# A change to a kernel

A Trainium2 kernel in Tile. Each change is traced through the code before it is run; then its result is given, and at the end why.

## The inputs

From the reference program:

~~~python
D_MODEL = 1024
BATCH = 1
SEQ = 1024
DEPTH = 2
PLE_DIM = 256
ROPE_THETA = 500000.0
MAX_POS_OFFSET = 4096
A_HEAD_DIM = 64
A_HEADS = D_MODEL // (2 * A_HEAD_DIM)
A_ROT = A_HEAD_DIM // 4
A_PATTERNS = ((128, 1), (512, 4), (2048, 16))
B_HEADS = D_MODEL // 128
B_Q_LORA = 3 * D_MODEL // 8
B_KV_LORA = D_MODEL // 4
B_NOPE = 64
B_ROPE = 32
B_V = 64
C_HEAD_DIM = 64
C_HEADS = D_MODEL // (2 * C_HEAD_DIM)
C_ROT = C_HEAD_DIM // 4
D_FF = 256 * math.ceil(8 * D_MODEL / 3 / 256)
CONV_WIDTH = 3
Q_BLOCK = 128
LN_EPS = 1e-5
RMS_EPS = 1e-6
NEG_INF = -1e30
N_AB = (DEPTH + 1) // 2
N_C = DEPTH // 2
ALPHA = (2 * DEPTH) ** 0.25
BETA = (8 * DEPTH) ** -0.25
A_WIDTH = A_HEADS * A_HEAD_DIM
AB_IN = 3 * A_WIDTH + B_Q_LORA + B_KV_LORA + B_ROPE
AB_MIX = A_WIDTH + B_HEADS * B_V
C_QK = C_HEADS * 2 * C_HEAD_DIM
C_MIX = C_HEADS * 2 * C_HEAD_DIM
kernel_name = "hybrid_dilated_mla_diff_encoder"
~~~

The reference program's inputs, by name, type and shape:

~~~text
x: float32 [1, 1024, 1024]
p: float32 [2, 1, 1024, 256]
positions: int32 [1, 1024]
ab_w_in: float32 [1, 1024, 2208]
ab_q_norm: float32 [1, 384]
ab_w_q_up: float32 [1, 384, 768]
ab_kv_norm: float32 [1, 256]
ab_w_kv_up: float32 [1, 256, 1024]
ab_w_out: float32 [1, 1024, 1024]
c_w_qkv: float32 [1, 1024, 3072]
c_lambda: float32 [1, 4, 64]
c_subln: float32 [1, 128]
c_w_out: float32 [1, 1024, 1024]
ln_mix_g: float32 [2, 1024]
ln_mix_b: float32 [2, 1024]
ffn_w_gate: float32 [2, 1024, 2816]
ffn_w_up: float32 [2, 1024, 2816]
ffn_conv_w: float32 [2, 3, 2816]
ffn_conv_b: float32 [2, 2816]
ffn_w_down: float32 [2, 2816, 1024]
ln_ffn_g: float32 [2, 1024]
ln_ffn_b: float32 [2, 1024]
ple_w_gate: float32 [2, 1024, 1024]
ple_w_proj: float32 [2, 256, 1024]
~~~

## The kernel

This version passes the check below.

~~~python
import math
from contextlib import ExitStack
import concourse.bass as bass
import concourse.tile as tile
from concourse import bass_utils, mybir
from concourse._compat import with_exitstack
F32 = mybir.dt.float32
F32R = mybir.dt.float32r
I32 = mybir.dt.int32
AF = mybir.ActivationFunctionType
ALU = mybir.AluOpType
AX = mybir.AxisListType
P = 128
NT = 8
NK = 8
NF = 22
ALPHA = 4.0 ** 0.25
LN_EPS = 1e-5
RMS_EPS = 1e-6
B_SCALE = 96.0 ** -0.5
LAM_INIT = 0.8 - 0.6 * math.exp(-0.3)
N_UNITS = 36
GRP = 2
@with_exitstack
def tile_hybrid_encoder(
    ctx: ExitStack,
    tc: tile.TileContext,
    x_in: bass.AP,
    xT_in: bass.AP,
    pT_in: bass.AP,
    pos: bass.AP,
    invf: bass.AP,
    ident_in: bass.AP,
    mask_in: bass.AP,
    w_a: bass.AP,
    w_cq: bass.AP,
    w_ckv: bass.AP,
    w_qup: bass.AP,
    w_kvup: bass.AP,
    gain_b: bass.AP,
    w_abo: bass.AP,
    w_c: bass.AP,
    lam_in: bass.AP,
    subln: bass.AP,
    w_co: bass.AP,
    ln_mg: bass.AP,
    ln_mb: bass.AP,
    ln_fg: bass.AP,
    ln_fb: bass.AP,
    w_gate: bass.AP,
    w_up: bass.AP,
    conv: bass.AP,
    w_down: bass.AP,
    w_ple: bass.AP,
    w_pp: bass.AP,
    out: bass.AP,
):
    nc = tc.nc
    cp = ctx.enter_context(tc.tile_pool(name="cp", bufs=1))
    sm = ctx.enter_context(tc.tile_pool(name="sm", bufs=6))
    up = ctx.enter_context(tc.tile_pool(name="up", bufs=N_UNITS))
    ps = ctx.enter_context(tc.tile_pool(name="ps", bufs=2, space=bass.MemoryType.PSUM))
    dr = ctx.enter_context(tc.tile_pool(name="dr", bufs=1, space=bass.MemoryType.DRAM))
    count = [0]
    def nm(s):
        count[0] += 1
        return f"{s}_{count[0]}"
    def unit(s, shape, dt=F32):
        return up.tile(shape, dt, tag="u", name=nm(s))
    def runit(s, shape):
        return unit(s, shape, F32R)
    class Region:
        def __init__(self, kb):
            self.cm = tc.tile_pool(name=nm("rg"), bufs=8 if kb == 3 else 6)
            self.pool = self.cm.__enter__()
        def tile(self, s, shape, dt=F32R):
            return self.pool.tile(shape, dt, tag="r", name=nm(s))
        def raw(self, s, shape):
            return self.pool.tile(shape, F32, tag="raw", name=nm(s), bufs=2)
        def close(self):
            self.cm.__exit__(None, None, None)
    region = [None]
    def new_region(kb):
        if region[0] is not None:
            region[0].close()
        region[0] = Region(kb)
    def rtile(s, shape, dt=F32R):
        return region[0].tile(s, shape, dt)
    def small(s, shape, dt=F32, bufs=6):
        return sm.tile(shape, dt, tag=s, name=nm(s), bufs=bufs)
    def mid1(s, shape, dt=F32, tag="nat"):
        return sm.tile(shape, dt, tag=tag, name=nm(s), bufs=3 if tag == "nat" else 2)
    def mid2(s, shape, dt=F32):
        return sm.tile(shape, dt, tag="mid2", name=nm(s), bufs=4)
    def big(s, shape, dt=F32):
        return sm.tile(shape, dt, tag="big", name=nm(s), bufs=1)
    def bank(s):
        return ps.tile([P, 512], F32, tag="b", name=nm(s), bufs=4)
    def banks2(s):
        return ps.tile([P, 1024], F32, tag="s", name=nm(s), bufs=2)
    def f32(ap):
        return ap.bitcast(F32)
    def blocks(ap):
        return ap.rearrange("p (k q) -> p k q", q=P)
    def tk(t):
        return slice((t % 4) * P, (t % 4) * P + P)
    def pool_copy(o, i):
        nc.gpsimd.tensor_scalar(o, i, 1.0, 1.0, op0=ALU.mult, op1=ALU.mult)
    def lo_part(lo, src, hi):
        nc.vector.tensor_tensor(lo, src, f32(hi), op=ALU.subtract)
    def split(raw, h, l, hi=None, lo=None):
        if hi is nc.scalar:
            nc.scalar.copy(h, raw)
        else:
            pool_copy(h, raw)
        (lo or nc.vector).tensor_tensor(l, raw, f32(h), op=ALU.subtract)
    def load_split(dram, shape, s, make=runit, hi=None, lo=None):
        r = region[0].raw(s + "r", shape)
        nc.sync.dma_start(out=r, in_=dram)
        h, l = make(s + "h", shape), make(s + "l", shape)
        split(r, h, l, hi, lo)
        return h, l
    def mm3(o, lh, ll, rh, rl, start, stop):
        nc.tensor.matmul(o, lhsT=lh, rhs=rh, start=start, stop=False)
        nc.tensor.matmul(o, lhsT=lh, rhs=rl, start=False, stop=False)
        nc.tensor.matmul(o, lhsT=ll, rhs=rh, start=False, stop=stop)
    def transpose(o, i):
        nc.tensor.transpose(o, in_=i, identity=ident)
    ident = cp.tile([P, P], F32, name="ident")
    nc.sync.dma_start(out=ident, in_=ident_in)
    ones = cp.tile([P, P], F32, name="ones")
    nc.vector.memset(ones, 1.0)
    mhalf = cp.tile([P, 1], F32, name="mhalf")
    nc.vector.memset(mhalf, -0.5)
    eps_ln = cp.tile([P, 1], F32, name="eps_ln")
    nc.vector.memset(eps_ln, LN_EPS)
    C2a = cp.tile([P, NT, 16], F32, name="C2a")
    S2a = cp.tile([P, NT, 16], F32, name="S2a")
    C2b = cp.tile([P, NT, 32], F32, name="C2b")
    S2b = cp.tile([P, NT, 32], F32, name="S2b")
    def rope_tables():
        shp = [P, NT, 24]
        post = cp.tile([P, NT], I32, name="post")
        nc.sync.dma_start(out=post, in_=pos)
        posf = cp.tile([P, NT], F32, name="posf")
        nc.vector.tensor_copy(posf, post)
        iv = cp.tile([P, 24], F32, name="iv")
        nc.sync.dma_start(out=iv, in_=invf.partition_broadcast(P))
        ang = mid1("ang", shp)
        nc.vector.tensor_tensor(
            ang, posf.unsqueeze(2).to_broadcast(shp), iv.unsqueeze(1).to_broadcast(shp), op=ALU.mult
        )
        two_pi = 2.0 * math.pi
        big_c = 12582912.0
        c1 = 6.28125
        c2 = 1.9350051879882812e-3
        c3 = two_pi - c1 - c2
        res = []
        for quarter, shift in ((0.0, 0.0), (0.25, math.pi / 2)):
            k = mid2("k", shp)
            r = mid1("r", shp)
            nc.vector.tensor_scalar(k, ang, 1.0 / two_pi, quarter, op0=ALU.mult, op1=ALU.add)
            nc.vector.tensor_scalar(k, k, big_c, None, op0=ALU.add)
            nc.vector.tensor_scalar(k, k, big_c, None, op0=ALU.subtract)
            for j, c in enumerate((c1, c2, c3)):
                nc.vector.scalar_tensor_tensor(r, k, -c, r if j else ang, op0=ALU.mult, op1=ALU.add)
            if shift:
                nc.vector.tensor_scalar(r, r, shift, None, op0=ALU.add)
            nc.vector.tensor_scalar(r, r, 3.1415925, -3.1415925, op0=ALU.min, op1=ALU.max)
            nc.scalar.activation(r, r, AF.Sin)
            res.append(r)
        sn, cs = res
        for half in range(2):
            nc.vector.tensor_copy(C2a[:, :, half * 8:half * 8 + 8], cs[:, :, 0:8])
            nc.vector.tensor_copy(C2b[:, :, half * 16:half * 16 + 16], cs[:, :, 8:24])
        nc.vector.tensor_scalar(S2a[:, :, 0:8], sn[:, :, 0:8], -1.0, None, op0=ALU.mult)
        nc.vector.tensor_copy(S2a[:, :, 8:16], sn[:, :, 0:8])
        nc.vector.tensor_scalar(S2b[:, :, 0:16], sn[:, :, 8:24], -1.0, None, op0=ALU.mult)
        nc.vector.tensor_copy(S2b[:, :, 16:32], sn[:, :, 8:24])
    def rope(src, dst, c2, s2, n, half):
        shp = [P, n, 2 * half]
        t1 = small("rope1", shp, bufs=2)
        t2 = small("rope2", shp, bufs=2)
        cb = c2.unsqueeze(1).to_broadcast(shp)
        sb = s2.unsqueeze(1).to_broadcast(shp)
        eng = nc.gpsimd
        eng.tensor_tensor(t1, src, cb, op=ALU.mult)
        eng.tensor_tensor(t2[:, :, 0:half], src[:, :, half:2 * half], sb[:, :, 0:half], op=ALU.mult)
        eng.tensor_tensor(t2[:, :, half:2 * half], src[:, :, 0:half], sb[:, :, half:2 * half], op=ALU.mult)
        if len(dst.shape) == 4:
            shp = [P, n, dst.shape[2], 2 * half]
            eng.tensor_tensor(dst, t1.unsqueeze(2).to_broadcast(shp), t2.unsqueeze(2).to_broadcast(shp), op=ALU.add)
        else:
            eng.tensor_tensor(dst, t1, t2, op=ALU.add)
    convt = cp.tile([P, 2, NF, 4], F32, name="convt")
    gain = cp.tile([P, 5], F32, name="gain")
    sub = cp.tile([P, 1], F32, name="sub")
    lam2 = cp.tile([P, 2], F32, name="lam2")
    neglam = cp.tile([P, 1], F32, name="neglam")
    def constants():
        nc.sync.dma_start(out=convt, in_=conv)
        nc.sync.dma_start(out=gain, in_=gain_b)
        nc.sync.dma_start(out=sub, in_=subln)
        nc.vector.tensor_scalar(sub, sub, 1.0 - LAM_INIT, None, op0=ALU.mult)
        lamt = mid1("lamt", [P, 4, 64])
        nc.sync.dma_start(out=lamt, in_=lam_in.partition_broadcast(P))
        for i in range(2):
            nc.vector.tensor_tensor(lamt[:, 2 * i, :], lamt[:, 2 * i, :], lamt[:, 2 * i + 1, :], op=ALU.mult)
            nc.vector.tensor_reduce(out=lam2[:, i:i + 1], in_=lamt[:, 2 * i, :], axis=AX.X, op=ALU.add)
        nc.scalar.activation(lam2, lam2, AF.Exp)
        nc.vector.tensor_tensor(neglam, lam2[:, 1:2], lam2[:, 0:1], op=ALU.subtract)
        nc.vector.tensor_scalar(neglam, neglam, LAM_INIT, None, op0=ALU.subtract)
    mix = [dr.tile([NK, P, 1024], F32, name=f"mix{i}") for i in range(2)]
    xres = dr.tile([NT, P, 1024], F32, name="xres")
    def transposed(xn, put):
        for b in range(2):
            pt = blocks(bank("xt"))
            for j in range(4):
                k = 4 * b + j
                transpose(pt[:, j, :], xn[:, k * P:(k + 1) * P])
            put(b, pt)
    class XTok:
        def __init__(self):
            self.h, self.l = [None] * NT, [None] * NT
        def put(self, t, xn):
            self.h[t] = runit("xth", [P, NK, P])
            self.l[t] = runit("xtl", [P, NK, P])
            def put(b, pt):
                h, l = self.h[t][:, 4 * b:4 * b + 4, :], self.l[t][:, 4 * b:4 * b + 4, :]
                nc.scalar.copy(h, pt)
                lo_part(l, pt, h)
            transposed(xn, put)
        def load(self, t):
            self.raw = unit("x0r", [P, NK, P])
            nc.sync.dma_start(out=self.raw, in_=xT_in[t])
        def split(self, t):
            self.h[t], self.l[t] = runit("xth", [P, NK, P]), runit("xtl", [P, NK, P])
            nc.scalar.copy(self.h[t], self.raw)
            lo_part(self.l[t], self.raw, self.h[t])
        def tok(self, k, t):
            return self.h[t][:, k, :], self.l[t][:, k, :]
    class XHalf:
        def __init__(self):
            self.h, self.l = [None] * 2, [None] * 2
        def put(self, t, xn):
            hf = t // 4
            if t % 4 == 0:
                self.h[hf] = [runit("xhh", [P, 2, 512]) for _ in range(4)]
                self.l[hf] = [runit("xhl", [P, 2, 512]) for _ in range(4)]
            def put(b, pt):
                for j in range(2):
                    h = self.h[hf][2 * b + j][:, :, tk(t)]
                    l = self.l[hf][2 * b + j][:, :, tk(t)]
                    nc.scalar.copy(h, pt[:, 2 * j:2 * j + 2, :])
                    lo_part(l, pt[:, 2 * j:2 * j + 2, :], h)
            transposed(xn, put)
        def half(self, k, hf):
            return self.h[hf][k // 2][:, k % 2, :], self.l[hf][k // 2][:, k % 2, :]
    class PT:
        def __init__(self):
            self.h = [runit("pth", [P, 4, 256]) for _ in range(2)]
            self.l = [runit("ptl", [P, 4, 256]) for _ in range(2)]
        def put(self, t, pr):
            sl = slice((t % 2) * P, (t % 2) * P + P)
            def put(b, pt):
                nc.scalar.copy(self.h[b][:, :, sl], pt)
                lo_part(self.l[b][:, :, sl], pt, self.h[b][:, :, sl])
            transposed(pr, put)
        def at(self, k):
            return self.h[k // 4][:, k % 4, :], self.l[k // 4][:, k % 4, :]
    def exp_rows(dst, s, negmax, l):
        nc.scalar.activation(dst, s, AF.Exp, bias=negmax, scale=1.0, accum_out=l)
    def av_pair(vat, odd, pt, oT, q4):
        po = bank("av")[:, 0:256]
        for k in range(NK):
            h, l = pt.at(k)
            nc.tensor.matmul(po, lhsT=vat(k), rhs=h, start=k == 0, stop=False)
            nc.tensor.matmul(po, lhsT=vat(k), rhs=l, start=False, stop=k == NK - 1)
        m, c = (slice(64, 128), slice(0, 64)) if odd else (slice(0, 64), slice(64, 128))
        tmp = mid1("avt", [P, 256], tag="avt")
        nc.scalar.copy(tmp[m, :], po[c, :])
        nc.vector.tensor_tensor(oT[m, q4 * 256:q4 * 256 + 256], po[m, :], tmp[m, :], op=ALU.add)
    def pipeline(items, fill):
        n = len(items)
        items[0].prep()
        items[1].prep()
        items[0].a()
        pending = None
        for i in range(n):
            if i + 2 < n:
                items[i + 2].prep()
            if i + 1 < n:
                items[i + 1].a()
            fill(i)
            if pending is not None:
                pending.c()
                pending = None
            items[i].b()
            if items[i].t % 2 == 1:
                pending = items[i]
        pending.c()
    def spread(steps, first, last):
        n = max(1, last - first + 1)
        state = [0]
        def fill(i):
            want = len(steps) if i >= last else (max(0, i - first + 1) * len(steps)) // n
            while state[0] < want:
                steps[state[0]]()
                state[0] += 1
        return fill
    class Block64:
        def __init__(self, xt, wdram, is_a):
            self.xt, self.wdram, self.is_a = xt, wdram, is_a
            self.ks, self.v, self.q = [None] * 2, [None] * 2, None
            self.nat = {}
            self.qt = {}
        def load(self):
            self.w = [load_split(self.wdram[:, 2 * i:2 * i + 2, :], [P, 2, 384], "w", rtile, lo=nc.gpsimd) for i in range(4)]
        def steps(self):
            out = []
            for t in range(NT):
                out.append(lambda t=t: self.project(t))
            out.append(lambda: self.keys(NT - 2))
            out.append(lambda: self.keys(NT - 1))
            return out
        def project(self, t):
            hf = t // 4
            if t % 4 == 0:
                self.ks[hf] = runit("ks", [P, 2, 512])
                self.v[hf] = runit("v", [P, 4, 256])
                if hf == 0:
                    self.q = unit("q", [P, NT, 2, 64])
            pp = bank("pp")
            for k in range(NK):
                xh, xl = self.xt.tok(k, t)
                wh, wl = self.w[k // 2]
                mm3(pp[:, 0:384], xh, xl, wh[:, k % 2, :], wl[:, k % 2, :], k == 0, k == NK - 1)
            if t > 1:
                self.keys(t - 2)
            nat = mid1("nat", [P, 4, 64])
            nc.scalar.copy(nat, pp[:, 0:256].rearrange("p (j d) -> p j d", j=4))
            vt = self.v[hf][:, t % 4, :]
            if self.is_a:
                psv = pp[:, 256:384].rearrange("p (j d) -> p j d", j=2)
                vh = vt.rearrange("p (b d) -> p b d", d=64)[:, 0::3, :]
                vl = vt[:, 64:192].rearrange("p (b d) -> p b d", d=64)
            else:
                psv, vh, vl = pp[:, 256:384], vt[:, 0:128], vt[:, 128:256]
            nc.scalar.copy(vh, psv)
            lo_part(vl, psv, vh)
            rope(nat[:, :, 0:16], nat[:, :, 0:16], C2a[:, t, :], S2a[:, t, :], 4, 8)
            pool_copy(self.q[:, t], nat[:, 0:2, :])
            self.nat[t] = nat
        def keys(self, t):
            nat = self.nat.pop(t)
            pt = bank("kt")[:, 0:P]
            transpose(pt, nat[:, 2:4, :].rearrange("p j d -> p (j d)"))
            for j in range(2):
                h, l = (slice(0, 64), slice(64, 128)) if j == 0 else (slice(64, 128), slice(0, 64))
                ks = self.ks[t // 4][:, j, tk(t)]
                nc.scalar.copy(ks[h], pt[h])
                lo_part(ks[l], pt[h], ks[h])
        def query(self, t, js):
            n = len(js)
            q2 = mid1("q2", [P, n, 2, 64], tag="q2")
            pool_copy(q2, self.q[:, t, js[0]:js[0] + n, :].unsqueeze(2).to_broadcast([P, n, 2, 64]))
            pt = blocks(bank("qt"))
            for i in range(n):
                transpose(pt[:, i, :], q2[:, i].rearrange("p a d -> p (a d)"))
            qt = mid2("qt", [P, 2, n, P], F32R)
            nc.scalar.activation(qt[:, 0], pt[:, 0:n, :], AF.Copy, scale=0.125)
            nc.vector.scalar_tensor_tensor(qt[:, 1], pt[:, 0:n, :], 0.125, f32(qt[:, 0]), op0=ALU.mult, op1=ALU.subtract)
            return qt
        def scores(self, qt, i, j):
            s = banks2("s")
            for kh in range(2):
                for hl in range(2):
                    nc.tensor.matmul(s[:, kh * 512:kh * 512 + 512], lhsT=qt[:, hl, i, :], rhs=self.ks[kh][:, j, :],
                                     start=hl == 0, stop=hl == 1)
            return s
    class ItemA:
        def __init__(self, blk, j, t, mask, st):
            self.blk, self.j, self.t, self.mask, self.st = blk, j, t, mask, st
        def prep(self):
            self.qt = self.blk.query(self.t, [self.j])
        def a(self):
            s = self.blk.scores(self.qt, 0, self.j)
            nmx, l, mx, r = (small(x, [P, 1]) for x in ("nmx", "l", "mx", "r"))
            off = 896 - P * self.t
            e = unit("e", [P, 1024])
            nc.vector.tensor_tensor_reduce(out=e, in0=s, in1=self.mask[:, off:off + 1024], scale=1.0, scalar=-3e38,
                                           op0=ALU.add, op1=ALU.max, accum_out=mx)
            nc.vector.tensor_scalar(nmx, mx, -1.0, None, op0=ALU.mult)
            exp_rows(e, e, nmx, l)
            nc.vector.reciprocal(r, l)
            nc.gpsimd.tensor_scalar(e, e, r, 1.0, op0=ALU.mult, op1=ALU.mult)
            self.e = e
        def b(self):
            if self.t % 2 == 0:
                self.st["pt"] = PT()
            self.st["pt"].put(self.t, self.e)
            self.pt = self.st["pt"]
        def c(self):
            if self.j == 0 and self.t == 1:
                self.st["oT"] = unit("oT", [P, 1024])
            oT = self.st["oT"]
            av_pair(lambda k: self.blk.v[k // 4][:, k % 4, self.j * P:(self.j + 1) * P], self.j == 1, self.pt, oT,
                    self.t // 2)
            if self.j == 1 and self.t == NT - 1:
                self.st["sink"](oT)
    class BlockB:
        def __init__(self, cT, group, pair):
            self.cT, self.g, self.pr = cT, group, pair
            self.k = [None] * 2
            self.v = [None] * 2
            self.nat = {}
        def steps(self):
            out = []
            if self.pr % 2 == 0:
                out += [self.g.load] + [lambda t=t: self.g.project(t) for t in range(NT)]
            out.append(self.load)
            out += [lambda t=t: self.project(t) for t in range(NT)]
            out.append(lambda: self.keys(NT - 1))
            return out
        def load(self):
            self.w = self.cT.gain_split(w_kvup[self.pr], [P, 2, 256], 3, "wk")
        def project(self, t):
            hf = t // 4
            if t % 4 == 0:
                self.k[hf] = (runit("kh", [96, 2, 512]), runit("kl", [96, 2, 512]))
                self.v[hf] = runit("v", [P, 4, 256])
            pk = bank("pk")
            for k in range(2):
                ch, cl = self.cT.tok(3 + k, t)
                mm3(pk[:, 0:256], ch, cl, self.w[k][0], self.w[k][1], k == 0, k == 1)
            if t:
                self.keys(t - 1)
            rkv = self.cT.rkv[:, t:t + 1]
            nat = mid1("natk", [P, 2, 96])
            nc.scalar.activation(nat[:, :, 0:64], pk[:, 0:128].rearrange("p (j d) -> p j d", j=2), AF.Copy, scale=rkv)
            pool_copy(nat[:, :, 64:96], self.cT.kpe[:, t, :].unsqueeze(1).to_broadcast([P, 2, 32]))
            psv = pk[:, 128:256].rearrange("p (j d) -> p j d", j=2)
            vt = self.v[hf][:, t % 4, :]
            vh = vt.rearrange("p (b d) -> p b d", d=64)[:, 0::3, :]
            vl = vt[:, 64:192].rearrange("p (b d) -> p b d", d=64)
            nc.scalar.activation(vh, psv, AF.Copy, scale=rkv)
            nc.vector.scalar_tensor_tensor(vl, psv, rkv, f32(vh), op0=ALU.mult, op1=ALU.subtract)
            self.nat[t] = nat
        def keys(self, t):
            nat = self.nat.pop(t)
            pt = blocks(bank("kt"))
            for j in range(2):
                transpose(pt[0:96, j, :], nat[:, j, :])
            h, l = (x[:, :, tk(t)] for x in self.k[t // 4])
            nc.scalar.copy(h, pt[0:96, 0:2, :])
            lo_part(l, pt[0:96, 0:2, :], h)
    class GroupB:
        def __init__(self, cT, g):
            self.cT, self.g = cT, g
            self.q = [None] * 4
        def load(self):
            self.w = (self.cT.gain_split(w_qup[self.g, :, 0:2, :], [P, 2, 384], 0, "wq")
                      + self.cT.gain_split(w_qup[self.g, :, 2:3, :], [P, 1, 384], 2, "wq"))
        def project(self, t):
            if t % 2 == 0:
                self.q[t // 2] = unit("q", [P, 2, 4, 96])
            pq = bank("pq")
            for k in range(3):
                ch, cl = self.cT.tok(k, t)
                mm3(pq[:, 0:384], ch, cl, self.w[k][0], self.w[k][1], k == 0, k == 2)
            q = self.q[t // 2][:, t % 2]
            nc.scalar.activation(q, pq[:, 0:384].rearrange("p (h d) -> p h d", h=4), AF.Copy,
                                 scale=self.cT.rq[:, t:t + 1])
            rope(q[:, :, 64:96], q[:, :, 64:96], C2b[:, t, :], S2b[:, t, :], 4, 16)
    class ItemB:
        def __init__(self, blk, j, t, st):
            self.blk, self.j, self.t, self.st = blk, j, t, st
        def prep(self):
            t = self.t
            pt = bank("qt")[0:96, 0:P]
            transpose(pt, self.blk.g.q[t // 2][:, t % 2, 2 * (self.blk.pr % 2) + self.j, :])
            qt = mid2("qt", [96, 2, P], F32R)
            nc.scalar.copy(qt[:, 0], pt)
            lo_part(qt[:, 1], pt, qt[:, 0])
            self.qt = qt
        def a(self):
            s = banks2("s")
            for kh in range(2):
                h, l = self.blk.k[kh]
                mm3(s[:, kh * 512:kh * 512 + 512], self.qt[:, 0], self.qt[:, 1], h[:, self.j, :], l[:, self.j, :],
                    True, True)
            nmx, l, r = (small(x, [P, 1]) for x in ("nmx", "l", "r"))
            nc.vector.tensor_reduce(out=nmx, in_=s, axis=AX.X, op=ALU.max, negate=True)
            e = unit("e", [P, 1024])
            exp_rows(e, s, nmx, l)
            nc.vector.reciprocal(r, l)
            nc.gpsimd.tensor_scalar(e, e, r, 1.0, op0=ALU.mult, op1=ALU.mult)
            self.e = e
        b = ItemA.b
        c = ItemA.c
    class Latent:
        def __init__(self, xt):
            self.xt = xt
            self.rq = cp.tile([P, NT], F32, name="rq")
            self.rkv = cp.tile([P, NT], F32, name="rkv")
            self.kpe = region[0].pool.tile([P, NT, 32], F32, tag="kpe", name="kpe", bufs=1)
            self.cq, self.ckv = [None] * 4, [None] * 2
            self.late = None
        def gain_split(self, dram, shape, k0, s):
            r = region[0].raw(s + "r", shape)
            nc.sync.dma_start(out=r, in_=dram)
            h, l = rtile(s + "h", shape), rtile(s + "l", shape)
            for k in range(shape[1]):
                gk = gain[:, k0 + k:k0 + k + 1]
                nc.gpsimd.tensor_scalar(h[:, k, :], r[:, k, :], gk, 1.0, op0=ALU.mult, op1=ALU.mult)
                nc.vector.scalar_tensor_tensor(l[:, k, :], r[:, k, :], gk, f32(h[:, k, :]), op0=ALU.mult, op1=ALU.subtract)
            return [(h[:, k, :], l[:, k, :]) for k in range(shape[1])]
        def tok(self, k, t):
            if k < 3:
                return tuple(x[:, t % 2, k, :] for x in self.cq[t // 2])
            return tuple(x[:, t % 4, k - 3, :] for x in self.ckv[t // 4])
        def load(self, n, dram):
            self.w = [load_split(dram[:, 2 * i:2 * i + 2, :], [P, 2, n], "wb", rtile) for i in range(4)]
        def steps(self):
            out = [lambda: self.load(384, w_cq)]
            out += [lambda t=t: self.project(t, 384) for t in range(NT)]
            out += [lambda: self.load(288, w_ckv)]
            out += [lambda t=t: self.project(t, 288) for t in range(NT)]
            out += [self.turn]
            return out
        def project(self, t, n):
            isq = n == 384
            width, kk = (384, 3) if isq else (256, 2)
            per = 2 if isq else 4
            store = self.cq if isq else self.ckv
            if t % per == 0:
                store[t // per] = (runit("ch", [P, per, kk, P]), runit("cl", [P, per, kk, P]))
            pp = bank("pb")
            for k in range(NK):
                xh, xl = self.xt.tok(k, t)
                wh, wl = self.w[k // 2]
                mm3(pp[:, 0:n], xh, xl, wh[:, k % 2, :], wl[:, k % 2, :], k == 0, k == NK - 1)
            self.turn()
            nb = mid2("nb", [P, 384])
            ss = small("ss", [P, 1])
            nc.scalar.copy(nb[:, 0:n], pp[:, 0:n])
            junk = mid2("junk", [P, 384])
            nc.scalar.activation(junk[:, 0:width], nb[:, 0:width], AF.Square, accum_out=ss)
            nc.gpsimd.tensor_scalar(ss, ss, 1.0 / width, RMS_EPS, op0=ALU.mult, op1=ALU.add)
            if isq:
                nc.gpsimd.tensor_tensor(ss, ss, mhalf, op=ALU.pow)
                nc.gpsimd.tensor_scalar(self.rq[:, t:t + 1], ss, B_SCALE, 1.0, op0=ALU.mult, op1=ALU.mult)
            else:
                nc.gpsimd.tensor_tensor(self.rkv[:, t:t + 1], ss, mhalf, op=ALU.pow)
                rope(nb[:, 256:288].unsqueeze(1), self.kpe[:, t:t + 1, :], C2b[:, t, :], S2b[:, t, :], 1, 16)
            self.late = nb, kk, [x[:, t % per] for x in store[t // per]]
        def turn(self):
            if self.late is None:
                return
            nb, kk, (h, l) = self.late
            self.late = None
            pt = blocks(bank("ct"))
            for j in range(kk):
                transpose(pt[:, j, :], nb[:, j * P:(j + 1) * P])
            nc.scalar.copy(h, pt[:, 0:kk, :])
            lo_part(l, pt[:, 0:kk, :], h)
    class ItemC:
        def __init__(self, blk, t, st):
            self.blk, self.t, self.st = blk, t, st
        def prep(self):
            self.qt = self.blk.query(self.t, [0, 1])
        def a(self):
            l = small("l2", [P, 2])
            es = []
            for j in range(2):
                s = self.blk.scores(self.qt, j, j)
                nmx = small("nmx", [P, 1])
                nc.vector.tensor_reduce(out=nmx, in_=s, axis=AX.X, op=ALU.max, negate=True)
                e = unit("e", [P, 1024])
                exp_rows(e, s, nmx, l[:, j:j + 1])
                es.append(e)
            r = small("r2", [P, 2])
            nc.vector.reciprocal(r, l)
            nc.vector.tensor_tensor(r[:, 1:2], r[:, 1:2], neglam, op=ALU.mult)
            nc.gpsimd.tensor_scalar(es[0], es[0], r[:, 0:1], 1.0, op0=ALU.mult, op1=ALU.mult)
            nc.vector.scalar_tensor_tensor(es[0], es[1], r[:, 1:2], es[0], op0=ALU.mult, op1=ALU.add)
            self.e = es[0]
        b = ItemA.b
        def c(self):
            oT = self.st["oT"]
            po = bank("av")[:, 0:256]
            for k in range(NK):
                h, l = self.pt.at(k)
                vk = self.blk.v[k // 4][:, k % 4, :]
                mm3(po, vk[:, 0:128], vk[:, 128:256], h, l, k == 0, k == NK - 1)
            q4 = self.t // 2
            nc.scalar.copy(oT[:, q4 * 256:q4 * 256 + 256], po)
            if self.t == NT - 1:
                self.st["sink"](oT)
    class LN:
        def __init__(self, g, b):
            gb = big("lngb", [P, 2, 1024])
            self.g, self.b = gb[:, 0, :], gb[:, 1, :]
            nc.sync.dma_start(out=self.g, in_=g.partition_broadcast(P))
            nc.sync.dma_start(out=self.b, in_=b.partition_broadcast(P))
        def __call__(self, x, last=False):
            st = small("st", [P, 2, 6], bufs=3)
            mv = small("mv", [P, 2], bufs=3)
            rs = small("rs", [P, 1], bufs=3)
            for i in range(2):
                nc.vector.bn_stats(out=st[:, i, :], in_=x[:, i * 512:i * 512 + 512])
            nc.vector.bn_aggr(out=mv, in_=st)
            nc.gpsimd.tensor_scalar(rs, mv[:, 1:2], 1.0, LN_EPS, op0=ALU.mult, op1=ALU.add)
            nc.gpsimd.tensor_tensor(rs, rs, mhalf, op=ALU.pow)
            nc.vector.tensor_scalar(x, x, mv[:, 0:1], rs, op0=ALU.subtract, op1=ALU.mult)
            nc.vector.tensor_tensor(x, x, self.g, op=ALU.mult)
            (nc.vector if last else nc.gpsimd).tensor_tensor(x, x, self.b, op=ALU.add)
    def out_weights(wdram):
        w = []
        return w, [lambda: new_region(4)] + [
            lambda k=k: w.append(load_split(wdram[k], [P, 1024], "wo", rtile if k < 3 else runit)) for k in range(NK)]
    def mixer_ab(xt):
        mask = big("mask", [P, 1920])
        st = {}
        last = {}
        def sink(i):
            def f(oT):
                if i < 7:
                    nc.sync.dma_start(out=mix[0][i], in_=oT)
                last["oT"] = oT
            return f
        ablk = [Block64(xt, w_a[i], True) for i in range(4)]
        new_region(3)
        xt.load(0)
        ablk[0].load()
        for t in range(NT):
            if t:
                xt.load(t)
            if t == 1:
                constants()
            if t == 5:
                nc.sync.dma_start(out=mask, in_=mask_in)
            xt.split(t)
            ablk[0].project(t)
        ablk[0].keys(NT - 2)
        ablk[0].keys(NT - 1)
        cT = Latent(xt)
        grp = [GroupB(cT, g) for g in range(2)]
        bblk = [BlockB(cT, grp[i // 2], i) for i in range(4)]
        items, fills = [], []
        for i in range(4):
            sti = {"sink": sink(i)}
            items += [ItemA(ablk[i], j, t, mask, sti) for j in range(2) for t in range(NT)]
            if i < 3:
                fills.append(spread([ablk[i + 1].load] + ablk[i + 1].steps(), 16 * i, 16 * i + 13))
            else:
                fills.append(spread(cT.steps() + bblk[0].steps(), 16 * i, 16 * i + 13))
        for i in range(4):
            sti = {"sink": sink(4 + i)}
            items += [ItemB(bblk[i], j, t, sti) for j in range(2) for t in range(NT)]
            if i < 3:
                fills.append(spread(bblk[i + 1].steps(), 64 + 16 * i, 64 + 16 * i + 13))
            else:
                w, steps = out_weights(w_abo)
                fills.append(spread(steps, 64 + 16 * i, 64 + 16 * i + 14))
        pipeline(items, lambda i: fills[i // 16](i))
        return w, last["oT"]
    def mixer_c(xt):
        new_region(3)
        oT2 = big("oT2", [P, 2, 1024])
        last = {}
        def sink(i):
            def f(oT):
                if i < 7:
                    nc.sync.dma_start(out=mix[1][i], in_=oT)
                last["oT"] = oT
            return f
        blk = [Block64(xt, w_c[i], False) for i in range(8)]
        blk[0].load()
        for f in blk[0].steps():
            f()
        items, fills = [], []
        for i in range(8):
            sti = {"sink": sink(i), "oT": oT2[:, i % 2, :] if i < 7 else unit("oT", [P, 1024])}
            items += [ItemC(blk[i], t, sti) for t in range(NT)]
            if i < 7:
                fills.append(spread([blk[i + 1].load] + blk[i + 1].steps(), 8 * i, 8 * i + 6))
            else:
                w, steps = out_weights(w_co)
                fills.append(spread(steps, 8 * i, 8 * i + 6))
        pipeline(items, lambda i: fills[i // 8](i))
        return w, last["oT"]
    def out_proj(i, w, oT, xsrc, xt):
        ln = LN(ln_mg[i], ln_mb[i])
        xns, m = [], {}
        def load(t):
            if t == NT:
                return
            mr = region[0].raw("mr", [P, NK, P])
            nc.sync.dma_start(out=mr[:, 0:7, :], in_=mix[i].rearrange("k p q -> p k q")[:, 0:7, t * P:(t + 1) * P])
            nc.scalar.copy(mr[:, 7, :], oT[:, t * P:(t + 1) * P])
            if i == 1:
                for a, b in ((0, 4), (4, 7), (7, 8)):
                    sq = mid2("sq", [P, b - a, P])
                    nc.scalar.activation(sq, mr[:, a:b], AF.Square)
                    pss = blocks(bank("ss"))[:, 0:b - a, :]
                    nc.tensor.matmul(pss, lhsT=ones, rhs=sq, start=True, stop=True)
                    nc.scalar.activation(sq, pss, AF.Ln, bias=eps_ln, scale=1.0 / 128)
                    nc.scalar.activation(sq, sq, AF.Exp, scale=-0.5)
                    nc.vector.scalar_tensor_tensor(mr[:, a:b], mr[:, a:b], sub, sq, op0=ALU.mult, op1=ALU.mult)
            mh, ml = runit("mh", [P, NK, P]), runit("ml", [P, NK, P])
            for a, b in ((0, 7), (7, 8)):
                split(mr[:, a:b], mh[:, a:b], ml[:, a:b])
            m[t] = mh, ml
        def linear(t):
            mh, ml = m.pop(t)
            xr = unit("xn", [P, 1024])
            nc.sync.dma_start(out=xr, in_=xsrc[t])
            for n in range(2):
                sl = slice(512 * n, 512 * n + 512)
                po = bank("po")
                for k in range(NK):
                    mm3(po, mh[:, k, :], ml[:, k, :], w[k][0][:, sl], w[k][1][:, sl], k == 0, k == NK - 1)
                nc.vector.scalar_tensor_tensor(xr[:, sl], xr[:, sl], ALPHA, po, op0=ALU.mult, op1=ALU.add)
            xns.append(xr)
        load(0)
        for t in range(NT):
            load(t + 1)
            linear(t)
            if t:
                xt.put(t - 1, xns[t - 1])
            ln(xns[t], t == NT - 1)
        return xns, lambda: xt.put(NT - 1, xns[NT - 1])
    def ffn(i, xt, xns, late, prefetch):
        w = {}
        def load(m):
            if m < 2 * NF:
                w[m] = load_split((w_gate, w_up)[m % 2][i, m // 2], [P, NK, P], "wf", rtile)
        def linear(m, dst):
            wh, wl = w.pop(m)
            for hf in range(2):
                if m == 0 and hf == 1:
                    late()
                for k in range(NK):
                    xh, xl = xt.half(k, hf)
                    mm3(dst[:, hf * 512:hf * 512 + 512], wh[:, k, :], wl[:, k, :], xh, xl, k == 0, k == NK - 1)
        def down(group, first):
            for t in range(NT):
                for n in range(2):
                    sl = slice(512 * n, 512 * n + 512)
                    po = bank("pd")
                    for a, (gh, gl, wd) in enumerate(group):
                        mm3(po, gh[:, t * P:(t + 1) * P], gl[:, t * P:(t + 1) * P], wd[0][:, sl], wd[1][:, sl],
                            a == 0, a == len(group) - 1)
                    if first:
                        nc.vector.scalar_tensor_tensor(xns[t][:, sl], xns[t][:, sl], ALPHA, po,
                                                       op0=ALU.mult, op1=ALU.add)
                    else:
                        nc.vector.tensor_tensor(xns[t][:, sl], xns[t][:, sl], po, op=ALU.add)
        load(0)
        load(1)
        group, ready = [], None
        c2 = big("c", [P, 2, 1024])
        done = 0
        for f in range(NF):
            load(2 * f + 2)
            pa = banks2("pa")
            linear(2 * f, pa)
            if ready is not None:
                down(ready, done == 0)
                done += 1
                ready = None
            c = c2[:, f % 2, :]
            cw = convt[:, i, f, :]
            nc.scalar.activation(c, pa, AF.Identity, bias=cw[:, 3:4], scale=cw[:, 1:2])
            nc.vector.scalar_tensor_tensor(c[:, 1:1024], pa[:, 0:1023], cw[:, 0:1], c[:, 1:1024],
                                           op0=ALU.mult, op1=ALU.add)
            nc.vector.scalar_tensor_tensor(c[:, 0:1023], pa[:, 1:1024], cw[:, 2:3], c[:, 0:1023],
                                           op0=ALU.mult, op1=ALU.add)
            load(2 * f + 3)
            pu = banks2("pu")
            linear(2 * f + 1, pu)
            wd = load_split(w_down[i, f], [P, 1024], "wd")
            nc.scalar.activation(c, c, AF.Gelu_apprx_tanh)
            nc.vector.tensor_tensor(c, c, pu, op=ALU.mult)
            gh, gl = runit("gh", [P, 1024]), runit("gl", [P, 1024])
            nc.scalar.copy(gh, c)
            lo_part(gl, c, gh)
            group.append((gh, gl, wd))
            if len(group) == GRP or f == NF - 1:
                ready, group = group, []
        prefetch()
        down(ready, False)
    def ple_weights(i):
        w, wp = [], []
        def load():
            for k in range(2):
                wp.append(load_split(w_pp[i, k], [P, 1024], "wp", rtile, nc.scalar, nc.gpsimd))
            for k in range(NK):
                w.append(load_split(w_ple[i, k], [P, 1024], "wg", rtile if k < 1 else runit, nc.scalar,
                                    nc.gpsimd if k % 2 else nc.vector))
        return w, wp, load
    def ple(i, w, wp, xns, sink):
        ln = LN(ln_fg[i], ln_fb[i])
        st = {}
        def norm(t):
            if t == NT:
                return
            pr = mid1("pr", [P, 2, P])
            nc.sync.dma_start(out=pr, in_=pT_in[i, :, :, t * P:(t + 1) * P])
            prh, prl = mid1("prh", [P, 2, P], F32R, "q2"), mid1("prl", [P, 2, P], F32R, "avt")
            split(pr, prh, prl)
            ln(xns[t], t == 0)
            st[t] = prh, prl
        def turn(t):
            if t == NT:
                return
            tt = XTok()
            tt.put(t, xns[t])
            st[t] += (tt,)
        def linear(t):
            prh, prl, tt = st.pop(t)
            xn = xns[t]
            sg = unit("sg", [P, 1024])
            for n in range(2):
                sl = slice(512 * n, 512 * n + 512)
                pe = bank("pe")
                for k in range(2):
                    mm3(pe, prh[:, k, :], prl[:, k, :], wp[k][0][:, sl], wp[k][1][:, sl], k == 0, k == 1)
                pg = bank("pg")
                for k in range(NK):
                    xh, xl = tt.tok(k, t)
                    mm3(pg, xh, xl, w[k][0][:, sl], w[k][1][:, sl], k == 0, k == NK - 1)
                nc.scalar.activation(sg[:, sl], pg, AF.Sigmoid)
                nc.vector.tensor_tensor(sg[:, sl], sg[:, sl], pe, op=ALU.mult)
                nc.gpsimd.tensor_tensor(xn[:, sl], xn[:, sl], sg[:, sl], op=ALU.add)
        norm(0)
        turn(0)
        for t in range(NT):
            norm(t + 1)
            linear(t)
            turn(t + 1)
            if t:
                sink(t - 1, xns[t - 1])
        sink(NT - 1, xns[NT - 1])
    xt = XTok()
    rope_tables()
    for i in range(2):
        if i == 0:
            w, oT = mixer_ab(xt)
        else:
            tc.keep_in_program_order(nc.scalar.preload_act_table_set("natural_log_exp_and_others"))
            w, oT = mixer_c(xt)
        xh = XHalf()
        xns, late = out_proj(i, w, oT, x_in if i == 0 else xres, xh)
        w, wp, load = ple_weights(i)
        ffn(i, xh, xns, late, load)
        if i == 0:
            xt = XTok()
            def sink(t, xn):
                nc.sync.dma_start(out=xres[t], in_=xn)
                xt.put(t, xn)
        else:
            def sink(t, xn):
                nc.sync.dma_start(out=out[t], in_=xn)
        ple(i, w, wp, xns, sink)
    region[0].close()
_INVF_A = [1.0, 0.193922758102417, 0.03760603070259094, 0.00729266507551074, 0.001414213445968926,
           0.00027424818836152554, 5.3182957344688475e-05, 1.0313385246263351e-05]
_INVF_B = [1.0, 0.44036662578582764, 0.193922758102417, 0.08539710193872452, 0.03760603070259094,
           0.016560440883040428, 0.00729266507551074, 0.0032114461064338684, 0.001414213445968926,
           0.0006227724370546639, 0.00027424818836152554, 0.00012076974235242233, 5.3182957344688475e-05,
           2.3419997887685895e-05, 1.0313385246263351e-05, 4.541670477919979e-06]
def _layout(inputs):
    import numpy as np
    g = {k: np.asarray(v) for k, v in inputs.items()}
    a = {}
    x = g["x"][0]
    a["x"] = x.reshape(8, 128, 1024)
    a["xT"] = x.reshape(8, 128, 8, 128).transpose(0, 3, 2, 1)
    a["pT"] = g["p"][:, 0].transpose(0, 2, 1).reshape(2, 2, 128, 1024).transpose(0, 2, 1, 3)
    a["pos"] = g["positions"][0].reshape(8, 128).T
    a["invf"] = np.array(_INVF_A + _INVF_B, np.float32)
    a["ident"] = np.eye(128, dtype=np.float32)
    d = np.arange(1920)[None, :] - 896 - np.arange(128)[:, None]
    cnt = ((abs(d) <= 64).astype(int) + ((abs(d) <= 256) & (d % 4 == 0)) + ((abs(d) <= 1024) & (d % 16 == 0)))
    a["mask"] = np.where(cnt > 0, np.log(np.maximum(cnt, 1)), -1e30).astype(np.float32)
    def ktiles(w):
        return w.reshape(-1, 128, w.shape[-1])
    wi = g["ab_w_in"][0]
    blocks = []
    for pr in range(4):
        s = slice(128 * pr, 128 * pr + 128)
        blocks.append(np.concatenate([wi[:, 0:512][:, s], wi[:, 512:1024][:, s], wi[:, 1024:1536][:, s]], 1))
    a["w_a"] = np.stack([ktiles(b).transpose(1, 0, 2) for b in blocks])
    a["w_cq"] = ktiles(wi[:, 1536:1920]).transpose(1, 0, 2)
    a["w_ckv"] = ktiles(wi[:, 1920:2208]).transpose(1, 0, 2)
    a["w_qup"] = g["ab_w_q_up"][0].reshape(3, 128, 2, 384).transpose(2, 1, 0, 3)
    kv = g["ab_w_kv_up"][0].reshape(2, 128, 4, 2, 2, 64).transpose(2, 1, 0, 4, 3, 5)
    a["w_kvup"] = kv.reshape(4, 128, 2, 256)
    a["gain_b"] = np.concatenate([g["ab_q_norm"][0].reshape(3, 128), g["ab_kv_norm"][0].reshape(2, 128)]).T
    a["w_abo"] = ktiles(g["ab_w_out"][0])
    wc = g["c_w_qkv"][0]
    a["w_c"] = np.stack([
        ktiles(np.concatenate([wc[:, o + 128 * h:o + 128 * h + 128] for o in (0, 1024, 2048)], 1)).transpose(1, 0, 2)
        for h in range(8)])
    a["lam"] = g["c_lambda"][0]
    a["subln"] = g["c_subln"][0].reshape(128, 1)
    a["w_co"] = ktiles(g["c_w_out"][0])
    for n, k in (("ln_mg", "ln_mix_g"), ("ln_mb", "ln_mix_b"), ("ln_fg", "ln_ffn_g"), ("ln_fb", "ln_ffn_b")):
        a[n] = g[k]
    for n, k in (("w_gate", "ffn_w_gate"), ("w_up", "ffn_w_up")):
        a[n] = g[k].reshape(2, 8, 128, 22, 128).transpose(0, 3, 2, 1, 4)
    cw = np.concatenate([g["ffn_conv_w"], g["ffn_conv_b"][:, None, :]], 1)
    a["conv"] = cw.reshape(2, 4, 22, 128).transpose(3, 0, 2, 1)
    a["w_down"] = g["ffn_w_down"].reshape(2, 22, 128, 1024)
    a["w_ple"] = g["ple_w_gate"].reshape(2, 8, 128, 1024)
    a["w_pp"] = g["ple_w_proj"].reshape(2, 2, 128, 1024)
    return {k: np.ascontiguousarray(v) for k, v in a.items()}
def kernel(**inputs):
    import concourse.bacc as _bacc
    import concourse.tile as _tile
    from concourse import mybir as _mybir
    from concourse.bass_utils import run_bass_kernel_spmd as _run
    nc = _bacc.Bacc("TRN2", target_bir_lowering=False, num_devices=1)
    arrays, args = {}, []
    for name, a in _layout(inputs).items():
        arrays[f"in_{name}_dram"] = a
        args.append(nc.dram_tensor(f"in_{name}_dram", a.shape, _mybir.dt.from_np(a.dtype), kind="ExternalInput").ap())
    args.append(nc.dram_tensor("out_0_dram", (8, 128, 1024), F32, kind="ExternalOutput").ap())
    with _tile.TileContext(nc) as tc:
        tile_hybrid_encoder(tc, *args)
    r = _run(nc, [arrays], core_ids=[0])
    return r.results[0]["out_0_dram"].reshape(1, 1024, 1024)
~~~

## The check

Each version is built for the chip and then run in the instruction-level simulator with its race detector on. The run must end, and the outputs must be finite and agree with the reference within bounds. A version can fail by a data race, a semaphore race, a deadlock, NaN or inf, wrong values, a read of memory that it has not written, or a refusal by the build. The simulator fills memory that was never written with NaN and refuses most reads of bytes that still belong to an earlier tile. Tile gives a tile its slot at its first write; tiles of one tag take their slots in the order in which the code first writes them, while other ready work may be reordered; a deadlock over slots is found when the kernel is built.

## Change 1, to the kernel above

~~~diff
--- before.py
+++ after.py
@@ -280,34 +280,39 @@
         tmp = mid1("avt", [P, 256], tag="avt")
         nc.scalar.copy(tmp[m, :], po[c, :])
         nc.vector.tensor_tensor(oT[m, q4 * 256:q4 * 256 + 256], po[m, :], tmp[m, :], op=ALU.add)
-    def pipeline(items, fill):
+    class Plan:
+        def __init__(self):
+            self.at = {}
+        def add(self, slot, place, *steps):
+            self.at.setdefault((slot, place), []).extend(steps)
+        def spread(self, steps, first, last):
+            n = last - first + 1
+            for j, step in enumerate(steps):
+                self.add(first + j * n // len(steps), "mid", step)
+        def run(self, slot, place):
+            for step in self.at.get((slot, place), ()):
+                step()
+    def pipeline(items, plan):
         n = len(items)
         items[0].prep()
         items[1].prep()
         items[0].a()
         pending = None
         for i in range(n):
+            plan.run(i, "first")
             if i + 2 < n:
                 items[i + 2].prep()
             if i + 1 < n:
                 items[i + 1].a()
-            fill(i)
+            plan.run(i, "mid")
             if pending is not None:
                 pending.c()
                 pending = None
             items[i].b()
             if items[i].t % 2 == 1:
                 pending = items[i]
+            plan.run(i, "last")
         pending.c()
-    def spread(steps, first, last):
-        n = max(1, last - first + 1)
-        state = [0]
-        def fill(i):
-            want = len(steps) if i >= last else (max(0, i - first + 1) * len(steps)) // n
-            while state[0] < want:
-                steps[state[0]]()
-                state[0] += 1
-        return fill
     class Block64:
         def __init__(self, xt, wdram, is_a):
             self.xt, self.wdram, self.is_a = xt, wdram, is_a
@@ -315,14 +320,14 @@
             self.nat = {}
             self.qt = {}
         def load(self):
-            self.w = [load_split(self.wdram[:, 2 * i:2 * i + 2, :], [P, 2, 384], "w", rtile, lo=nc.gpsimd) for i in range(4)]
-        def steps(self):
-            out = []
+            self.w = [load_split(self.wdram[:, 2 * i:2 * i + 2, :], [P, 2, 384], "w", rtile,
+                                 nc.gpsimd if i % 2 else nc.scalar, nc.vector) for i in range(4)]
+        def plan(self, plan, slot, per):
+            plan.add(slot - 1, "mid", self.load)
             for t in range(NT):
-                out.append(lambda t=t: self.project(t))
-            out.append(lambda: self.keys(NT - 2))
-            out.append(lambda: self.keys(NT - 1))
-            return out
+                plan.add(slot + per * t, "last" if t == 0 else "mid", lambda t=t: self.project(t))
+            plan.add(slot + per * (NT - 1), "mid", lambda: self.keys(NT - 2))
+            plan.add(slot + per * (NT - 1), "last", lambda: self.keys(NT - 1))
         def project(self, t):
             hf = t // 4
             if t % 4 == 0:
@@ -647,23 +652,23 @@
         cT = Latent(xt)
         grp = [GroupB(cT, g) for g in range(2)]
         bblk = [BlockB(cT, grp[i // 2], i) for i in range(4)]
-        items, fills = [], []
+        items, plan = [], Plan()
         for i in range(4):
             sti = {"sink": sink(i)}
             items += [ItemA(ablk[i], j, t, mask, sti) for j in range(2) for t in range(NT)]
             if i < 3:
-                fills.append(spread([ablk[i + 1].load] + ablk[i + 1].steps(), 16 * i, 16 * i + 13))
+                ablk[i + 1].plan(plan, max(1, 16 * i - 1), 2)
             else:
-                fills.append(spread(cT.steps() + bblk[0].steps(), 16 * i, 16 * i + 13))
+                plan.spread(cT.steps() + bblk[0].steps(), 16 * i, 16 * i + 13)
         for i in range(4):
             sti = {"sink": sink(4 + i)}
             items += [ItemB(bblk[i], j, t, sti) for j in range(2) for t in range(NT)]
             if i < 3:
-                fills.append(spread(bblk[i + 1].steps(), 64 + 16 * i, 64 + 16 * i + 13))
+                plan.spread(bblk[i + 1].steps(), 64 + 16 * i, 64 + 16 * i + 13)
             else:
                 w, steps = out_weights(w_abo)
-                fills.append(spread(steps, 64 + 16 * i, 64 + 16 * i + 14))
-        pipeline(items, lambda i: fills[i // 16](i))
+                plan.spread(steps, 64 + 16 * i, 64 + 16 * i + 14)
+        pipeline(items, plan)
         return w, last["oT"]
     def mixer_c(xt):
         new_region(3)
@@ -677,18 +682,22 @@
             return f
         blk = [Block64(xt, w_c[i], False) for i in range(8)]
         blk[0].load()
-        for f in blk[0].steps():
-            f()
-        items, fills = [], []
+        for t in range(NT):
+            blk[0].project(t)
+        blk[0].keys(NT - 2)
+        blk[0].keys(NT - 1)
+        items, plan = [], Plan()
         for i in range(8):
             sti = {"sink": sink(i), "oT": oT2[:, i % 2, :] if i < 7 else unit("oT", [P, 1024])}
             items += [ItemC(blk[i], t, sti) for t in range(NT)]
             if i < 7:
-                fills.append(spread([blk[i + 1].load] + blk[i + 1].steps(), 8 * i, 8 * i + 6))
+                blk[i + 1].plan(plan, 8 * i - 1, 1)
             else:
                 w, steps = out_weights(w_co)
-                fills.append(spread(steps, 8 * i, 8 * i + 6))
-        pipeline(items, lambda i: fills[i // 8](i))
+                plan.spread(steps, 8 * i, 8 * i + 6)
+        blk[1].load()
+        blk[1].project(0)
+        pipeline(items, plan)
         return w, last["oT"]
     def out_proj(i, w, oT, xsrc, xt):
         ln = LN(ln_mg[i], ln_mb[i])
~~~

### Trace

1. The diff, in order.
   - `pipeline` takes a `Plan` with places "first", "mid" and "last" instead of `fill(i)`.
   - The old `spread` closure becomes `Plan.spread`.
   - `Block64.load` changes engines: the high part runs on `nc.scalar` or `nc.gpsimd`, the low part on `nc.vector`. Tags `raw` (2 bufs) and `r` (8 bufs) are touched.
   - `Block64.steps` becomes `plan(plan, slot, per)`, which moves the first writes of `ks`, `v`, `q` (tag `u`, 36 bufs).
   - `mixer_ab` uses `max(1, 16 * i - 1), 2` for A blocks and `plan.spread` for the rest.
   - `mixer_c` uses `8 * i - 1, 1`, with block 1's load and `project(0)` issued by hand.

2. `Plan` mechanics. Iteration i runs "first", then `items[i + 2].prep()`, then `items[i + 1].a()`, then "mid", then `pending.c()`, `b()`, "last". Nothing is ever added at "first". Steps that share a key keep insertion order, through `extend`.

3. `Plan.spread` for latent plus B block 0: 19 + 19 = 38 steps, n = 14, first 48. Step j runs at 48 + 14j // 38: step 0 at 48, step 19 at 55, step 37 at 61. The old rule put step j at floor((14(j+1) - 1) / 38), so the new one is equal or at most one slot earlier. Item 64's `prep` comes at 62 and its `a()` at 63, both after 61. The B blocks end at 64 + 16i + 13 at the latest, also before the next block's items.

4. Load operands. `split(r, h, l, hi, lo)` with `hi` = `nc.scalar` takes `nc.scalar.copy(h, raw)`; otherwise it takes `pool_copy`. All operands are in SBUF, which ScalarE, VectorE and GpSimd may access. Each low part reads `h` after its write through the tile dependency. This is legal.

5. Block 1 in `mixer_ab`, planned at i = 0: slot = max(1, -1) = 1, per = 2.
   - The load goes to slot 0 "mid".
   - `project(0)` goes to slot 1 "last".
   - `project(t)` goes to slot 1 + 2t "mid": 3, 5, 7, 9, 11, 13, 15 for t = 1..7.
   - `keys(6)` goes to 15 "mid" and `keys(7)` to 15 "last".
   - Since `if t > 1: self.keys(t - 2)`, `keys(4)` runs at slot 13 and `keys(5)` only inside `project(7)` at slot 15 "mid".

6. Are all keys of block 1 written before its first scores? Items 16..31 belong to block 1. Item 16's `prep` at i = 14 reads `self.q[:, 0]`, written by `project(0)` at slot 1, so that read is covered. Item 16's `a()` runs at i = 15, through `items[i + 1].a()`, which precedes `plan.run(15, "mid")`.
   - It calls `scores`, which for kh = 0 and 1 reads `rhs=self.ks[kh][:, j, :]`, all 512 columns.
   - `ks[1]` holds tokens 4..7. Its tile object exists from `project(4)` at slot 9, and its first write is `keys(4)` at slot 13, covering columns 0:128.
   - Columns 128:512 belong to `keys(5)`, `keys(6)` and `keys(7)`, all traced after this read.
   - Dependencies come from traced access order, so those later writes are ordered after the read (a write after a read), not before it. No reordering can supply the values.

   The matmul on columns 512..1023 of the scores therefore reads 384 columns per partition that this tile never wrote. Depending on the slot, the bytes are virgin or belong to one of the earlier `u` tiles.

7. Is the error repeated for later A blocks?
   - Block 2: slot 15, `project(0)` at 15 "last", `project(7)` and `keys(6)` at 29 "mid", `keys(7)` at 29 "last". Item 32's `a()` is at i = 31, so it is covered.
   - Block 3: slot 31, done at 45. Item 48's `a()` is at 47, covered too.
   - Only the clamp `max(1, ...)` shifts block 1 two slots late.

8. Could a slot deadlock stop the build first? Block 2's load is at slot 14 "mid", while block 1's `project(7)` at slot 15 still reads block 1's eight `r` tiles. With 8 bufs the load's first writes must wait for that release. `project(7)` itself writes no new `r` or `u` tile (its new tiles are `nat` and PSUM banks) and does not depend on block 2's load. It can therefore run while the load waits, and no cycle is formed by the printed lines. How far the scheduler looks past a blocked instruction is not printed.

9. Tag `u` around slot 15: 16 xT tiles, 2 v of block 0, 5 of block 1, 3 of block 2, 4 of PT, about 2 `e`, 1 `oT`. That is 33 of 36. During the latent query pass: 16 + 5 + 8 + 4 + 2 + 1 = 36. The first `ckv` write comes in the `turn` of `project(1, 288)`, after the readers of xT tokens 0 and 1 are traced, so slots can free. It is tight but closes.

10. `mixer_c`. Block i + 1 has slot 8i - 1: `project(7)` at 8i + 6 "mid", `keys(7)` at 8i + 6 "last", and the next block's `a()` at 8i + 7. All keys are written. The next load also lands at "mid" of 8i + 6, but it is added by a later loop trip, so it follows `project(7)`. For i = 0, keys -2 and -1 never run, and the hand calls `blk[1].load()` and `blk[1].project(0)` stand in for exactly those two. This part is sound.

11. Ranking. The read in step 6 happens on every schedule, because program order itself places the readers before the writers. The slot wait in step 8 is only a possibility, and the printed lines give it an exit. NaN or wrong scores would only follow from the same read. The forecast is that the simulator meets block 1's first scores reading unwritten columns of `ks[1]`, and the version fails there.

Verdict before the run: it reads memory that it has not written, or goes out of bounds (chance of passing: 4 in 100).

### Result

The version read memory that it had not written, or went out of bounds.

~~~text
RuntimeError: Attempt to read data for sbuf tensor ks_272_1219 (id: 228) accessed memory that's potentially conflicting with
  - pth_292_1319 (line 69, id: 241)
~~~

## Trying a fix

Step 6 found this: `ks_272_1219` (id 228) is likely block 1's `ks[1]`, and `pth_292_1319` (id 241, line 69) the earlier `u` tile under its unwritten columns. Dropping the clamp ends `keys(7)` at slot 13; the steps at negative keys then need hand calls, as in `mixer_c`.

~~~diff
--- before.py
+++ after.py
@@ -658,5 +658,5 @@
             items += [ItemA(ablk[i], j, t, mask, sti) for j in range(2) for t in range(NT)]
             if i < 3:
-                ablk[i + 1].plan(plan, max(1, 16 * i - 1), 2)
+                ablk[i + 1].plan(plan, 16 * i - 1, 2)
             else:
                 plan.spread(cT.steps() + bblk[0].steps(), 16 * i, 16 * i + 13)
@@ -669,4 +669,6 @@
                 w, steps = out_weights(w_abo)
                 plan.spread(steps, 64 + 16 * i, 64 + 16 * i + 14)
+        ablk[1].load()
+        ablk[1].project(0)
         pipeline(items, plan)
         return w, last["oT"]
~~~

Block 1 now projects at slots 1 to 13 and finishes its keys before item 16's `a()` at 15; block 2 loads at 14, after the last reader of block 1's `r` tiles. The early `project(0)` adds only `v` and `q` to tag `u`, well under 36. The tightest count, 36 of 36 in the latent pass, is unchanged. A slot deadlock there is the remaining risk, but a small one. Chance of passing: 86 in 100.

The patched version passed the check.

The run passed the check that had failed; the patched version was not run on a chip. The patch cures the fault: block 1's keys are all traced before their first reader. The two hunks were tested only together. What it gives up is placement: block 1's load and `project(0)` precede the pipeline in the code. `mixer_c` already has such calls, and blocks 2 and 3 keep their slots.

## Why change 1 failed

The rule comes from the check's statement: a tile takes its slot at first write, and the simulator refuses most reads of bytes that still belong to an earlier tile, as unwritten columns of `ks[1]` did here. The old `spread` protected these lines. It issued block 1's 11 steps, the last `keys` included, by slot 13, before item 16's `a()` at i = 15. By the code's order, a chip would multiply by stale bytes, giving wrong scores (not run).

The trace in hindsight. Step 6 decided it, on the slot arithmetic of step 5, and reached the real cause. The numbers that `nm` puts into the names agree: counted through the code, 272 is the `ks` that block 1's `project(4)` makes at slot 9, and 292 is the first `pth` of item 10, first written at slot 10, before the first write of `ks[1]` at slot 13. Step 8 left open how far the scheduler looks past a blocked load. The failing run reached the simulator, so no slot deadlock stopped the build. In the patched version the load waits only for readers that come earlier in the code: `project(7)` of block 1 is at 13, before block 2's load at 14. Two details were off without touching the verdict. Step 8's list of the new tiles of `project(7)` leaves out `rope1` and `rope2`. Step 9 counts three tiles of block 2 around slot 15, where only `v` and `q` are written; `ks` is first written by `keys(0)` at slot 19, so the sum is 32.

To carry over. When pipeline steps are moved to explicit slots, find for each block the slot and the place within it of the last write that its first consumer needs, and compare it with that consumer's lookahead call. The write must come first in the code. Check a block that a clamp such as `max(1, ...)` shifts on its own, because the other blocks do not stand for it.
